# A change to a kernel

A Trainium2 kernel in raw Bass. Each change is traced through the code before it is run; then its result is given, and at the end why.

## The inputs

From the reference program:

~~~python
D_MODEL = 1024
BATCH = 1
SEQ = 1024
DEPTH = 1
D_MIX = D_MODEL
DIFF_WIDTH = D_MIX // 2
DIFF_HEADS = 4
DIFF_QK_DIM = 64
DIFF_V_DIM = DIFF_WIDTH // DIFF_HEADS
NSA_WIDTH = D_MIX - DIFF_WIDTH
NSA_HEADS = 8
NSA_HEAD_DIM = NSA_WIDTH // NSA_HEADS
NSA_KV_HEADS = 2
NSA_GROUP = NSA_HEADS // NSA_KV_HEADS
CMP_BLOCK = 32
CMP_STRIDE = 16
CMP_HIDDEN = 256
SEL_BLOCK = 64
SEL_TOPK = 8
N_LOCAL_BLOCKS = 2
FORCE_BONUS = 1000.0
WINDOW = 512
Q_BLOCK = 128
SEL_Q_BLOCK = 32
RMS_EPS = 1e-6
NEG_BIG = -1e30
COL_DIFF_Q = DIFF_HEADS * 2 * DIFF_QK_DIM
COL_DIFF_K = DIFF_HEADS * 2 * DIFF_QK_DIM
COL_DIFF_V = DIFF_WIDTH
COL_DIFF_Z = DIFF_WIDTH
COL_NSA_Q = NSA_WIDTH
COL_NSA_KV = 6 * NSA_KV_HEADS * NSA_HEAD_DIM
COL_NSA_Z = NSA_WIDTH
COL_NSA_GATE = 3 * NSA_HEADS
IN_COLS = COL_DIFF_Q + COL_DIFF_K + COL_DIFF_V + COL_DIFF_Z + COL_NSA_Q + COL_NSA_KV + COL_NSA_Z + COL_NSA_GATE
D_SSM = D_MODEL
SSM_HEAD_DIM = 64
SSM_HEADS = D_SSM // SSM_HEAD_DIM
SSM_GROUPS = 2
def setup_inputs(seed=0):
    out = dict(first_inputs(seed))
    for name, value in second_inputs(seed + 1).items():
        if name != "x":
            out[name + "_2"] = value
    return out
def setup_inputs(seed=0):
    import zlib
    import numpy as np
    out = dict(_drawn_inputs(seed))
    spreads = {}
    factors = {'norm_g': 2.929,
     'diff_q_norm_g': 5.6,
     'diff_k_norm_g': 7.11,
     'diff_lambda_q1': 64.0,
     'diff_lambda_k2': 3.408,
     'diff_subln_g': 17.455,
     'nsa_q_norm_g': 8.0,
     'nsa_k_norm_g': 8.0,
     'cmp_pos': 4.133,
     'cmp_b1': 8.0,
     'conv_b_2': 105.2,
     'd_skip_2': 200.0,
     'attn_sink_2': 62.125,
     'norm_mix_pre_2': 6.099,
     'a_log_2': 3.181,
     'ssm_norm_2': 29.694,
     'norm_mix_post_2': 22.71,
     'norm_mlp_pre_2': 22.489,
     'norm_mlp_post_2': 26.641}
    for name, (base, spread) in spreads.items():
        noise = np.random.default_rng([zlib.crc32(name.encode()), seed]).standard_normal(out[name].shape)
        drawn = base * np.exp(spread * noise) if base else spread * noise
        out[name] = __import__('jax').numpy.asarray(drawn.astype(out[name].dtype))
    for name, factor in factors.items():
        out[name] = (out[name] * factor).astype(out[name].dtype)
    return out
~~~

## The kernel

This version passes the check below. Parts that the changes do not touch are left out, as marked.

~~~python
import math
from contextlib import ExitStack
import concourse.bass as bass
from concourse import mybir
F32 = mybir.dt.float32
F32R = mybir.dt.float32r
BF16 = mybir.dt.bfloat16
I32 = mybir.dt.int32
ALU = mybir.AluOpType
ACT = mybir.ActivationFunctionType
AX_X = mybir.AxisListType.X
P = 128
SEQ = 1024
DM = 1024
NT = SEQ // P
KT = DM // P
EPS = 1e-6
MASKED = -1e30
# ... lines 19 to 24 left out
HD = 64
CMP_BLOCK, CMP_STRIDE, CMP_HIDDEN = 32, 16, 256
N_CMP = (SEQ - CMP_BLOCK) // CMP_STRIDE + 1
SEL_BLOCK = 64
N_SEL = SEQ // SEL_BLOCK
WINDOW = 512
# ... lines 31 to 33 left out
SSM_HEADS = 16
# ... lines 35 to 37 left out
ATT_HEADS = 16
ATT_KV = 4
WIN2 = 128
C_Z, C_XBC, C_DT, C_Q, C_K, C_V = 0, 1024, 2560, 2592, 3616, 3872
# ... lines 42 to 51 left out
    def at(self, name, kb, shape, dtype):
        self.n += 1
        return self.nc.alloc_sbuf_tensor_at(f"{name}_{self.n}", shape, dtype,
                                            offset=ARENA + CONST_KB * KB + int(kb * KB))
# ... lines 56 to 65 left out
class Chain:
    def __init__(self, eng, sem):
        self.eng, self.sem, self.n = eng, sem, 0
    def link(self, ins):
        ins.then_inc(self.sem, 1)
        self.n += 1
        self.eng.wait_ge(self.sem, self.n)
def f32(ap):
    return ap.bitcast(F32)
def constants_stage(nc, sem, mem, a, S):
    C = {}
# ... lines 77 to 79 left out
    mem.kept = mem.const_at
# ... lines 81 to 86 left out
    pool_s, dve_s = sem("const_pool"), sem("const_dve")
    S["gain1"] = sem("gain1")
    with nc.Block() as block:
        @block.sync
        def _(sp):
            sp.dma_start(C["gain"][:], a["norm_g"][0].partition_broadcast(P)).then_inc(S["gain1"], 16)
        @block.gpsimd
        def _(pool):
            ch = Chain(pool, pool_s)
            nc.gpsimd.iota(it[:], pattern=[[1, SEQ]], base=-(SEQ - P), channel_multiplier=-1).then_inc(pool_s, 1)
            nc.gpsimd.iota(itw[:], pattern=[[1, WINDOW + P]], base=-WINDOW, channel_multiplier=-1).then_inc(pool_s, 1)
            ch.n = 2
            ch.link(nc.gpsimd.memset(C["ident"][:], 0.0))
            ch.link(nc.gpsimd.affine_select(out=C["ident"][:], in_=C["ident"][:], compare_op=ALU.not_equal,
                                            fill=1.0, base=0, pattern=[[-1, P]], channel_multiplier=1))
            ch.link(nc.gpsimd.memset(C["eps"][:], EPS))
            ch.link(nc.gpsimd.memset(one16[:], 1.0))
            ch.link(nc.gpsimd.affine_select(out=one16[:], in_=one16[:], compare_op=ALU.is_ge, fill=0.0,
                                            base=0, pattern=[[1, SEQ]], channel_multiplier=-SEL_BLOCK))
            ch.link(nc.gpsimd.affine_select(out=one16[:], in_=one16[:], compare_op=ALU.is_ge, fill=0.0,
                                            base=SEL_BLOCK - 1, pattern=[[-1, SEQ]], channel_multiplier=SEL_BLOCK))
            ch.link(nc.gpsimd.tensor_copy(C["blk1"][:], one16[:]))
            pool.wait_ge(dve_s, 2)
            ch.link(nc.gpsimd.affine_select(out=C["dist"][:], in_=C["dist"][:], compare_op=ALU.is_ge, fill=MASKED,
                                            base=SEQ - P, pattern=[[-1, SEQ]], channel_multiplier=1))
            ch.link(nc.gpsimd.affine_select(out=C["wdist"][:], in_=C["wdist"][:], compare_op=ALU.is_ge, fill=MASKED,
                                            base=WINDOW, pattern=[[-1, WINDOW + P]], channel_multiplier=1))
            ch.link(nc.gpsimd.affine_select(out=C["wdist"][:], in_=C["wdist"][:], compare_op=ALU.is_gt, fill=MASKED,
                                            base=0, pattern=[[1, WINDOW + P]], channel_multiplier=-1))
        @block.vector
        def _(dve):
            dve.wait_ge(pool_s, 2)
            nc.vector.tensor_copy(C["dist"][:], it[:]).then_inc(dve_s, 1)
# ... lines 120 to 126 stand in the diff
    with nc.Block() as block:
        if load:
            @block.sync
            def _(sp):
                load(sp)
        @block.vector
        def _(dve):
            ch = Chain(dve, dve_chain)
            def lo(t):
# ... lines 136 to 142 stand in the diff
                                            ALU.subtract).then_inc(lo_done, 1)
            for t in range(NT):
                if t >= 2:
                    dve.wait_ge(tr_ready, (t - 1) * halves)
                prep(dve, ch, t, rowbuf[t % 2]).then_inc(rows_ready, 1)
                if t >= 1:
# ... lines 149 to 151 left out
        def _(pe):
            for t in range(NT):
                pe.wait_ge(rows_ready, t + 1)
                for h in range(halves):
                    u = t * halves + h
                    if u >= 8:
                        pe.wait_ge(lo_done, u - 7)
                    for i in range(4):
                        k = 4 * h + i
                        last = nc.tensor.transpose(psum[u % 8][:, i * P:(i + 1) * P],
                                                   rowbuf[t % 2][:, k * P:(k + 1) * P], ident[:])
                    last.then_inc(tr_ready, 1)
        @block.scalar
        def _(act):
            if act_prep:
# ... lines 167 to 177 stand in the diff
        self.act, self.dve, self.frees, self.k_needs = act, dve, frees, k_needs
        self.n_acc = NT if rows else 2 * (ncols // P)
def gemm_stage(nc, sem, name, mem, ring_kb, jobs, psum, pool_jobs=None):
    RAW, RING = 3, 3
    raw = [mem.at(f"{name}raw{i}", ring_kb + 2 * i, [P, 512], F32) for i in range(RAW)]
# ... lines 183 to 187 left out
    act_out, dve_out = sem(name + "_act_out"), sem(name + "_dve_out")
# ... lines 189 to 200 left out
    table = {w: {} for w in ("act", "dve")}
# ... lines 202 to 217 left out
        def _(sp):
            for n, (j, k) in enumerate(steps):
                if n >= RAW:
                    sp.wait_ge(lo_ready, n - RAW + 1)
                for view, c0 in jobs[j].w:
                    src = view(k)
                    dst = c0(raw[n % RAW]) if callable(c0) else raw[n % RAW][:, c0:c0 + src.shape[1]]
                    sp.dma_start(dst, src).then_inc(w_in[n % RAW], 16)
        if pool_jobs:
            @block.gpsimd
            def _(pool):
                pool_jobs(pool, act_out, dve_out, table)
# ... lines 230 to 302 left out
class Take:
    def __init__(self, run, on=lambda a: True):
        self.run, self.on = run, on
def even(a):
    return a % 2 == 0
# ... lines 308 to 313 left out
def w_view(w, col, n):
    return lambda k: w[k * P:(k + 1) * P, col:col + n]
# ... lines 316 to 331 left out
    in_s, pool_s, dve_s, act_s = sem("p1_in"), sem("p1_pool"), sem("p1_dve"), sem("p1_act")
    with nc.Block() as block:
        @block.sync
        def _(sp):
            for n, i in names:
                sp.dma_start(raw[:, i, :], a[n][0].partition_broadcast(P)).then_inc(in_s, 16)
            for i in range(3):
                sp.dma_start(raw[:, 3 + i, :], a["nsa_k_norm_g"][0, i].partition_broadcast(P)).then_inc(in_s, 16)
            for i, n in enumerate(("q1", "k1", "q2", "k2")):
                sp.dma_start(raw[:, 6 + i, :], a["diff_lambda_" + n][0].partition_broadcast(P)).then_inc(in_s, 16)
            sp.dma_start(C["subln"][:], a["diff_subln_g"][0].partition_broadcast(P)).then_inc(in_s, 16)
# ... lines 343 to 389 left out
        def _(act):
            act.wait_ge(dve_s, 20)
            nc.scalar.activation(C["lam"][:, 2:4], C["lam"][:, 0:2], ACT.Exp).then_inc(act_s, 1)
# ... lines 393 to 407 left out
    col = [sum(i.nm for i in items[:n]) for n in range(len(items))]
# ... lines 409 to 411 left out
        blocks = [(m, hl) for hl in range(2 if it.key else 1) for m in range(it.nm)]
# ... lines 413 to 420 left out
        s, blocks = banks[b]
# ... lines 422 to 449 left out
            def evacuate(s):
                for b in range(bank_end[s - 1] if s else 0, bank_end[s]):
                    if b % 2 == 0:
                        act.wait_ge(tr_ready, b + 1)
                        for cols, dst, k in dests(b):
                            nc.scalar.activation(dst, psum[b % 8][:, cols].rearrange("p (m q) -> p m q", m=k),
                                                 ACT.Copy).then_inc(act_ev, 1)
# ... lines 457 to 503 left out
            def evacuate(s):
                for b in range(bank_end[s - 1] if s else 0, bank_end[s]):
                    if b % 2 == 1:
                        dve.wait_ge(tr_ready, b + 1)
                        for cols, dst, k in dests(b):
                            nc.vector.tensor_copy(dst, psum[b % 8][:, cols].rearrange("p (m q) -> p m q", m=k))\
                                .then_inc(dve_ev, 1)
# ... lines 511 to 540 left out
    w2 = mem.at("cw2", 142, [P, 2, 2, HD], F32)
# ... lines 542 to 553 left out
    aev, dev, h_s, hid_s = sem("c_aev"), sem("c_dev"), sem("c_h"), sem("c_hid")
# ... lines 555 to 557 left out
        src = psum[t % 4][p0:p0 + 64, :].rearrange("p (x v q) -> p x v q", x=2, v=2)
# ... lines 559 to 571 left out
        def _(pool):
            for x in range(2):
                for j in range(2):
                    nc.gpsimd.memset(hid[x][j][:], 0.0).then_inc(zero_s, 1)
            nc.gpsimd.memset(vbd[:], 0.0).then_inc(zero_s, 1)
            nc.gpsimd.memset(ones[:], 1.0).then_inc(zero_s, 1)
# ... lines 578 to 695 left out
    s_ready, e_in, e_out, p_ready = sem("cm_s"), sem("cm_ein"), sem("cm_eout"), sem("cm_p")
    t_ready, pT_ready, o_ready, chain = sem("cm_t"), sem("cm_pT"), sem("cm_o"), sem("cm_chain")
    sel_ready, selt_ready, selt_done, o_done = sem("cm_sel"), sem("cm_selt"), sem("cm_seltd"), sem("cm_od")
    one = sem("cm_one")
    with nc.Block() as block:
        @block.gpsimd
        def _(pool):
            nc.gpsimd.memset(imp[:], 0.0).then_inc(one, 1)
# ... lines 704 to 722 left out
                    last = nc.tensor.transpose(psum[2][:, b * P:(b + 1) * P], p2[:, b, :], C["ident"][:])
# ... lines 724 to 742 left out
        def _(act):
            for t in range(NT):
                act.wait_ge(e_in, t + 1)
                nc.scalar.activation(sc[t % B][:], sc[t % B][:], ACT.Exp).then_inc(e_out, 1)
                act.wait_ge(t_ready, t + 1)
                nc.scalar.activation(pT[:], psum[2][:].rearrange("p (b q) -> p b q", b=4), ACT.Copy)\
                    .then_inc(pT_ready, 1)
# ... lines 750 to 811 left out
class Unit:
    def __init__(self, t, q, k_hi, k_lo, k0, table, scale, v, dv, sel, coef, out, add,
                 k1=None, sink=None, out_free=None, out_col=0):
        self.sink, self.out_free = sink, out_free
        self.out_col = out_col
        self.t, self.q, self.k_hi, self.k_lo, self.k0, self.table, self.scale = t, q, k_hi, k_lo, k0, table, scale
        self.v, self.dv, self.sel, self.coef, self.out, self.add = v, dv, sel, coef, out, add
        self.n = ((t + 1 if k1 is None else k1) - k0) * P
        self.kt = self.n // P
def attention_stage(nc, sem, name, mem, C, units, maps, psum2, psum, x_kb, pt_kb, stat_kb, store=None,
                    width=SEQ, slots=4, ahead=2, lag=1):
    XR = slots
    x = [mem.at(f"{name}x", x_kb + width / 256 * i, [P, width], F32) for i in range(XR)]
    pt = [mem.at(f"{name}pt", pt_kb + 2 * i, [P, 4, P], F32) for i in range(4)]
    st = mem.at(f"{name}st", stat_kb, [P, 16, 8], F32)
    s_ready, m_ready, e_ready = sem(name + "_s"), sem(name + "_m"), sem(name + "_e")
    p_ready, t_ready, aev, dev = sem(name + "_p"), sem(name + "_t"), sem(name + "_aev"), sem(name + "_dev")
    o_ready, o_done, chain = sem(name + "_o"), sem(name + "_od"), sem(name + "_chain")
# ... lines 830 to 859 left out
    def evacuate(eng, c, copy, done):
        _, k, n = chunks[c]
        eng.wait_ge(t_ready, c + 1)
        if c >= 4:
            eng.wait_ge(o_ready, chunks[c - 4][0] + 1)
        copy(pt[c % 4][:, 0:n, :], psum[4 + c % 2][:, 0:n * P].rearrange("p (k q) -> p k q", k=n))\
            .then_inc(done, 1)
# ... lines 867 to 869 left out
            def _(sp):
                store(sp, o_done)
# ... lines 872 to 921 left out
            def copy(dst, src):
                return nc.scalar.activation(dst, src, ACT.Copy)
# ... lines 924 to 1008 left out
    rowbuf = [mem.at(f"{name}rb", kb + 4 * i, [P, DM], F32) for i in range(2)]
# ... lines 1010 to 1028 left out
    transposed_stage(nc, sem, name, C["ident"], DM, t_hi, t_lo, rowbuf, prep, psum, load=load, act_prep=act_prep)
# ... lines 1030 to 1049 left out
    psum = [big[:, 512 * i:512 * (i + 1)] for i in range(8)]
# ... lines 1051 to 1059 left out
    hT = [mem.at("hT", 89 + 32 * i, [P, KT, SEQ], F32R) for i in range(2)]
# ... lines 1061 to 1072 left out
    take_z, pool_jobs = silu_store(nc, "g1", sem, zst, {3: 0, 6: 512}, scr_z, None)
# ... lines 1074 to 1127 left out
    units = []
# ... lines 1129 to 1137 left out
    mT = [mem.at("mT", 89 + 32 * i, [P, KT, SEQ], F32R) for i in range(2)]
    zt = [mem.at("zt", 8 * i, [P, DM], F32) for i in range(2)]
    rowbuf = [mem.at("mrow", 73 + 4 * i, [P, DM], F32) for i in range(2)]
# ... lines 1141 to 1194 left out
def params2_stage(nc, sem, mem, a, C, x1_out):
    mem.const_at = mem.kept
# ... lines 1197 to 1211 left out
    in_s, pool_s, act_s, dve_s = sem("p2_in"), sem("p2_pool"), sem("p2_act"), sem("p2_dve")
    with nc.Block() as block:
# ... lines 1214 to 1227 left out
        def _(pool):
# ... lines 1229 to 1233 left out
            for name, fill in (("tri", 0.0), ("trineg", MASKED)):
                for d, sign in ((0, 1), (1, -1)):
                    ch.link(nc.gpsimd.affine_select(out=C[name][:, d, :], in_=C[name][:, d, :], compare_op=ALU.is_ge,
                                                    fill=fill, base=0, pattern=[[sign, P]], channel_multiplier=-sign))
            for d, row in ((0, P - 1), (1, 0)):
                ch.link(nc.gpsimd.affine_select(out=C["edge"][:, d, :], in_=C["edge"][:, d, :],
                                                compare_op=ALU.is_equal, fill=0.0, base=-row, pattern=[[0, P]],
                                                channel_multiplier=1))
            for half in range(2):
                ch.link(nc.gpsimd.affine_select(out=hot[:], in_=hot[:], compare_op=ALU.not_equal, fill=1.0,
                                                base=-SSM_HEADS * half, pattern=[[-1, SSM_HEADS], [0, P]],
                                                channel_multiplier=1))
        @block.scalar
        def _(act):
            act.wait_ge(in_s, 16 * 11)
            nc.scalar.activation(C["nA"][:], C["nA"][:], ACT.Exp).then_inc(act_s, 1)
        @block.vector
        def _(dve):
            dve.wait_ge(act_s, 1)
            nc.vector.tensor_scalar(C["nA"][:], C["nA"][:], -1.0, None, ALU.mult).then_inc(dve_s, 1)
            dve.wait_ge(pool_s, 12)
# ... lines 1255 to 1290 stand in the diff
    diag = mem.at("cdiag", kb + 12, [P, XBC_TILES - ND, CONV, P], F32)
    acc_s, acc_taken, chain = sem("cv_acc"), sem("cv_acc_taken"), sem("cv_chain")
    diag_s, pe_s, pe_taken = sem("cv_diag"), sem("cv_pe"), sem("cv_pe_taken")
    with nc.Block() as block:
        @block.vector
        def _(dve):
            nc.vector.memset(xraw[:, :, 0:2], 0.0).then_inc(chain, 1)
            nc.vector.memset(xraw[:, :, SEQ + 2:SEQ + 4], 0.0).then_inc(chain, 1)
            dve.wait_ge(chain, 2)
            n = 2
            for j0 in range(0, ND, 2):
# ... lines 1302 to 1360 left out
    aev, dev, cb = sem("sp_aev"), sem("sp_dev"), sem("sp_cb")
# ... lines 1362 to 1474 left out
    r_ready, e_ready, g_ready = sem("sd_r"), sem("sd_e"), sem("sd_g")
# ... lines 1476 to 1560 left out
    x_ready, s_ready, st_ready, o_ready, y_done, chain = (sem("ss_x"), sem("ss_s"), sem("ss_st"), sem("ss_o"),
                                                          sem("ss_y"), sem("ss_chain"))
# ... lines 1563 to 1629 left out
def post_stage(nc, sem, name, mem, C, rows, gain_dram, res_dram, out_dram, kb, stored, wait_stored=True):
    R = 4
# ... lines 1632 to 1635 left out
    sq_s, root_s, done, chain = sem(name + "_sq"), sem(name + "_root"), sem(name + "_done"), sem(name + "_chain")
    with nc.Block() as block:
        @block.sync
        def _(sp):
            sp.dma_start(C["gain2"][:], gain_dram.partition_broadcast(P)).then_inc(g_in, 16)
            for t in range(NT):
                if t >= R:
                    sp.wait_ge(done, t - R + 1)
                sp.dma_start(res[t % R][:], res_dram[t * P:(t + 1) * P, :]).then_inc(r_in[t % R], 16)
        @block.scalar
        def _(act):
            for t in range(NT):
                if t:
                    act.wait_ge(sq_s, t)
                nc.scalar.activation(junk[:], rows[:, t, :], ACT.Square, accum_out=stat[:, 0, t:t + 1]).then_inc(sq_s, 1)
# ... lines 1651 to 1653 left out
            for t in range(NT):
                act.wait_ge(done, t + 1)
                act.dma_start(out_dram[t * P:(t + 1) * P, :], rows[:, t, :]).then_inc(stored, 16)
# ... lines 1657 to 1659 left out
        def _(dve):
            ch = Chain(dve, chain)
            dve.wait_ge(root_s, 1)
            ch.link(nc.vector.reciprocal(stat[:, 2, :], stat[:, 1, :]))
            dve.wait_ge(g_in, 16)
            for t in range(NT):
                ch.link(nc.vector.scalar_tensor_tensor(out=rows[:, t, :], in0=rows[:, t, :],
                                                       scalar=stat[:, 2, t:t + 1], in1=C["gain2"][:],
# ... lines 1668 to 1674 stand in the diff
    none = lambda eng, t: None
# ... lines 1676 to 1688 stand in the diff
                                                                              ALU.mult), odd),
                   frees=lambda acc: "act" if even(acc) else "dve")
    k_views = [(lambda k: w[k * P:(k + 1) * P, C_K:C_K + 256].rearrange("p (g d) -> p g d", g=ATT_KV),
                lambda raw, c=c: raw[:, :].rearrange("p (g c d) -> p g c d", g=ATT_KV, c=2)[:, :, c, :])
               for c in range(2)]
    def v_act(e, ch, t, ps, _):
# ... lines 1695 to 1728 stand in the diff
    z_job = lambda j, col: Job(hT, KT, [(w_view(w, col, 512), 0)], 512, True, act=take_z(j), frees=lambda t: "act")
    gemm_stage(nc, sem, "g3", mem, 153,
               [cols_job(lambda j: xraw[:, j, 2:2 + SEQ], 4 * i, C_XBC + 512 * i, 1.0) for i in range(3)]
               + [z_job(3, C_Z), z_job(4, C_Z + 512)], psum, pool_jobs=pool_jobs)
    xT = mem.at("xT", 89, [P, XBC_TILES, SEQ], F32)
    conv_stage(nc, sem, mem, C, xraw, xT, [big[:, 1024 * i:1024 * (i + 1)] for i in range(4)], 137)
    y = mem.at("y", 0, [P, NT, DM], F32)
    Brow = mem.at("Brow", 32, [P, NT, 2 * STATE], F32)
    CBT = mem.at("CBT", 40, [P, NT, SSM_GROUPS, P], F32)
    X = mem.at("Xrow", 48, [P, NT, DM], F32)
    V = {"big": big}
# ... lines 1740 to 1742 left out
    scan_prep_stage(nc, sem, mem, C, dt_raw, xT, X, Brow, CBT, V, psum, 145)
    xskip = mem.at("xskip", 89, [P, NT, DM], F32)
    scan_diag_stage(nc, sem, mem, C, X, CBT, V, y, xskip, psum, 145)
    scan_state_stage(nc, sem, mem, C, X, Brow, xT, V, y, psum, 145, 161)
# ... lines 1747 to 1751 left out
    with nc.Block() as block:
        @block.sync
        def _(sp):
            sp.dma_start(C["gain"][:], a["ssm_norm_2"][0].partition_broadcast(P)).then_inc(g_in, 16)
            for t in range(NT):
                if t >= 4:
                    sp.wait_ge(gated, t - 3)
                sp.dma_start(zt[t % 4][:], scr_z[t * P:(t + 1) * P, :]).then_inc(z_in[t % 4], 16)
            sp.wait_ge(g_in, 16)
        @block.vector
        def _(dve):
            for t in range(NT):
                dve.wait_ge(z_in[t % 4], 16 * (t // 4 + 1))
                nc.vector.tensor_tensor(y[:, t, :], y[:, t, :], zt[t % 4][:], ALU.mult).then_inc(gated, 1)
        @block.scalar
        def _(act):
            for t in range(NT):
# ... lines 1769 to 1771 left out
                nc.scalar.activation(junk[:], y[:, t, :], ACT.Square, accum_out=stat[:, 0, t:t + 1]).then_inc(sq_s, 1)
            act.wait_ge(sq_s, NT)
            nc.scalar.activation(stat[:, 1, :], stat[:, 0, :], ACT.Sqrt, scale=1.0 / DM, bias=C["eps"][:])\
                .then_inc(root_s, 1)
    mT = [mem.at("m2T", 57 + 64 * i, [P, 2 * KT, SEQ], F32R) for i in range(2)]
    rowbuf = [mem.at("m2rb", 32 + 4 * i, [P, DM], F32) for i in range(2)]
    stat2 = mem.at("ystat2", 40, [P, NT], F32)
    cp = sem("yg_cp")
    with nc.Block() as block:
        @block.vector
        def _(dve):
            nc.vector.reciprocal(stat2[:], stat[:, 1, :]).then_inc(cp, 1)
# ... lines 1784 to 1799 stand in the diff
               [Job(mT, 2 * KT, [(w_view(wo, c * 512, 512), 0)], 512, True,
                    **copy_rows(nc, lambda t, c=c: mix[:, t, c * 512:(c + 1) * 512])) for c in range(2)], psum)
    x2_out = sem("x2_out", pool_dma=True)
    post_stage(nc, sem, "p3", mem, C, mix, a["norm_mix_post_2"][0], x1_dram, x2_dram, 60, x2_out, wait_stored=False)
    end_part(nc, used)
    hT = [mem.at("h3T", 57 + 32 * i, [P, KT, SEQ], F32R) for i in range(2)]
# ... lines 1806 to 1809 left out
    def gain_loaded(eng, t):
        if t == 0:
            eng.wait_ge(g_in2, 16)
    norm_transposed(nc, sem, "n3", mem, C, lambda t: mix[:, t, :], hT[0], hT[1], psum, 121, load_gain, gain_loaded)
# ... lines 1814 to 1819 left out
    def up_job(g, half):
# ... lines 1821 to 1823 left out
        def run_act(act, ch, acc, ps, ctx):
            j, act_out, dve_out, table = ctx
            i = first + acc
            if i >= 3:
                pj, pa = (j, acc - 3) if acc >= 3 else (up_jobs[up_jobs.index(j) - 1], acc + 5)
                act.wait_ge(dve_out, table["dve"][pj, pa])
# ... lines 1830 to 1843 left out
        rows = wd[g * 1024:(g + 1) * 1024, :]
# ... lines 1845 to 1859 left out
    post_stage(nc, sem, "p4", mem, C, yo, a["norm_mlp_post_2"][0], x2_dram, out[0], 60, S["out"])
def semaphores(nc, used):
    def sem(name, pool_dma=False):
        s = nc.alloc_semaphore(name)
        if not pool_dma:
            used.append(s)
        return s
    return sem
def end_part(nc, used):
    with nc.Block() as block:
        @block.sync
        def _(sp):
            for s in used:
                sp.sem_clear(s)
    for s in used:
        nc.release_semaphore(s)
    used.clear()
def build(nc, a, out):
    mem = Mem(nc)
    S = {}
    used = []
    S["out"] = nc.alloc_semaphore("out_stored")
    sem = semaphores(nc, used)
    with ExitStack() as ctx:
        big_t = ctx.enter_context(nc.psum_tensor("banks", [P, 4096], F32))
# ... lines 1885 to 1897 stand in the diff
        "d_skip_2", "ssm_norm_2", "attn_sink_2", "w_out_2", "norm_mix_post_2", "norm_mlp_pre_2", "w_up_2",
        "w_down_2", "norm_mlp_post_2"]
def kernel(**inputs):
    import numpy as _np
    import concourse.bacc as _bacc
# ... lines 1903 to 1913 left out
~~~

## The check

Each version is built for the chip and then run in the instruction-level simulator with its race detector on. The run must end, and the outputs must be finite and agree with the reference within bounds. A version can fail by a data race, a semaphore race, a deadlock, NaN or inf, wrong values, a read of memory that it has not written, or a refusal by the build. The simulator fills memory that was never written with NaN and refuses most reads of bytes that still belong to an earlier tile. The race detector takes semaphore waits and drains, with what follows from them, as order. Queue order serves between TensorE's matmuls and transposes, except in the row-tile case below; on another engine it does not order a compute instruction's write after an earlier compute instruction's read, whatever the distance. It also counts as data races, when nothing orders them, two engines on one PSUM bank and 32-partition quadrant, reads included; two matmuls from different row tiles of one tiling mode into one bank and quadrant; and two Pool instructions in which different Q7 cores both read or both write the same 16 partitions, the cores being counted from each operand's start partition. A wait on an engine's compute instruction covers its earlier compute instructions. Most reads of SBUF or PSUM bytes last written under another tensor's name are refused, padding included.

## Change 1, to the kernel above

~~~diff
--- before.py
+++ after.py
@@ -120,7 +120,7 @@
             nc.vector.tensor_copy(C["wdist"][:], itw[:]).then_inc(dve_s, 1)
     return C
 def transposed_stage(nc, sem, name, ident, n_cols, t_hi, t_lo, rowbuf, prep, psum, load=None, act_prep=None,
-                     k0=0):
+                     act_after=None, pool_work=None):
     halves = n_cols // 512
     rows_ready, tr_ready = sem(name + "_rows"), sem(name + "_tr")
     hi_done, lo_done, dve_chain = sem(name + "_hi"), sem(name + "_lo"), sem(name + "_chain")
@@ -136,7 +136,7 @@
                 for h in range(halves):
                     u = t * halves + h
                     dve.wait_ge(hi_done, u + 1)
-                    k = k0 + 4 * h
+                    k = 4 * h
                     nc.vector.tensor_tensor(t_lo[:, k:k + 4, t * P:(t + 1) * P],
                                             psum[u % 8][:].rearrange("p (k q) -> p k q", k=4),
                                             f32(t_hi[:, k:k + 4, t * P:(t + 1) * P]),
@@ -167,11 +167,17 @@
                 act_prep(act)
             for u in range(NT * halves):
                 t, h = divmod(u, halves)
-                k = k0 + 4 * h
+                k = 4 * h
                 act.wait_ge(tr_ready, u + 1)
                 nc.scalar.activation(t_hi[:, k:k + 4, t * P:(t + 1) * P],
                                      psum[u % 8][:].rearrange("p (k q) -> p k q", k=4),
                                      ACT.Copy).then_inc(hi_done, 1)
+                if act_after and h == halves - 1:
+                    act_after(act, t)
+        if pool_work:
+            @block.gpsimd
+            def _(pool):
+                pool_work(pool)
 class Job:
     def __init__(self, A, nk, w, ncols, rows, act=None, dve=None, frees=None, k_needs=None):
         self.A, self.nk, self.w, self.ncols, self.rows = A, nk, w, ncols, rows
@@ -1255,36 +1261,249 @@
             nc.vector.tensor_copy(C["hot"][:], hot[:]).then_inc(dve_s, 1)
             nc.vector.tensor_copy(C["identr"][:], C["ident"][:]).then_inc(dve_s, 1)
             nc.vector.tensor_copy(C["trinegr"][:], C["trineg"][:]).then_inc(dve_s, 1)
-def window2_tables(nc, sem, mem, kb, tmp_kb):
+def slope2(h):
+    return 2.0 ** (-8.0 * (h + 1) / ATT_HEADS)
+def window2_tables(nc, sem, mem, tab_kb, small_kb, tmp_kb):
     n = 3 * P
-    tab = mem.at("wtab", kb, [P, ATT_HEADS, n], F32)
+    T = {"tab": mem.at("wtab", tab_kb, [P, n], BF16), "nsink": mem.at("wnsink", small_kb, [P, ATT_HEADS], F32),
+         "qscale": mem.at("wqscale", small_kb + 0.0625, [P, ATT_HEADS // 2], F32)}
     ramp = mem.at("wramp", tmp_kb, [P, n], I32)
-    base = mem.at("wbase", tmp_kb + 2, [P, n], F32)
-    neg = mem.at("wneg", tmp_kb + 4, [P, n], F32)
-    pool_s, dve_s = sem("wt_pool"), sem("wt_dve")
+    base = mem.at("wbase", tmp_kb + 1.5, [P, n], F32)
+    neg = mem.at("wneg", tmp_kb + 3, [P, n], F32)
+    T["ready"] = sem("wt_chain")
+    def build(pool, sink):
+        ch = Chain(pool, T["ready"])
+        for j in range(ATT_HEADS // 2):
+            for half in range(2):
+                ch.link(nc.gpsimd.memset(T["qscale"][64 * half:64 * half + 64, j:j + 1],
+                                         0.125 / slope2(2 * j + half)))
+        ch.link(nc.gpsimd.iota(ramp[:], pattern=[[1, n]], base=-P, channel_multiplier=-1))
+        ch.link(nc.gpsimd.tensor_copy(base[:], ramp[:]))
+        ch.link(nc.gpsimd.tensor_scalar(neg[:], base[:], -1.0, None, ALU.mult))
+        ch.link(nc.gpsimd.affine_select(out=base[:], in_=base[:], compare_op=ALU.is_ge, fill=0.0,
+                                        base=P, pattern=[[-1, n]], channel_multiplier=1))
+        ch.link(nc.gpsimd.affine_select(out=neg[:], in_=neg[:], compare_op=ALU.is_ge, fill=0.0,
+                                        base=-P, pattern=[[1, n]], channel_multiplier=-1))
+        ch.link(nc.gpsimd.tensor_tensor(base[:], base[:], neg[:], ALU.add))
+        ch.link(nc.gpsimd.affine_select(out=base[:], in_=base[:], compare_op=ALU.is_ge, fill=MASKED,
+                                        base=0, pattern=[[1, n]], channel_multiplier=-1))
+        ch.link(nc.gpsimd.affine_select(out=base[:], in_=base[:], compare_op=ALU.is_ge, fill=MASKED,
+                                        base=2 * P, pattern=[[-1, n]], channel_multiplier=1))
+        ch.link(nc.gpsimd.tensor_copy(T["tab"][:], base[:]))
+        ch.link(nc.gpsimd.tensor_scalar(T["nsink"][:], sink, -1.0, None, ALU.mult))
+    T["build"] = build
+    return T
+def window2_stage(nc, sem, mem, ident, qT, k_hi, k_lo, v2, T, q_kb, x_kb, pt_kb, y_kb, st_kb, psum, scr_yT):
+    X, AHEAD, LAG, PT, Y, R = 12, 2, 2, 4, 4, 8
+    G = ATT_HEADS // 4
+    NG = NT * G
+    tab, nsink = T["tab"], T["nsink"]
+    qs = [mem.at("w2qs", q_kb + 8 * i, [P, ATT_HEADS, P], F32R) for i in range(2)]
+    x = [mem.at("w2x", x_kb + 1.5 * i, [P, 3 * P], F32) for i in range(X)]
+    pt = [mem.at("w2pt", pt_kb + 2 * i, [P, 4, P], F32) for i in range(PT)]
+    yt = [mem.at("w2yt", y_kb + i, [P, 2, P], F32) for i in range(Y)]
+    low = mem.at("w2low", st_kb, [P, R, 4], F32)
+    tot = mem.at("w2tot", st_kb + 0.125, [P, R, 4], F32)
+    sk = mem.at("w2sk", st_kb + 0.25, [P, R, 2, 4], F32)
+    q_hi, q_lo = sem("w2_qhi"), sem("w2_qlo")
+    s_ready, m_ready, e_ready, p_ready = sem("w2_s"), sem("w2_m"), sem("w2_e"), sem("w2_p")
+    d_ready, k_ready, sum_ready = sem("w2_d"), sem("w2_k"), sem("w2_sum")
+    t_ready, aev, dev, v_ready = sem("w2_t"), sem("w2_aev"), sem("w2_dev"), sem("w2_v")
+    o_act, o_dve = sem("w2_oact"), sem("w2_odve")
+    y_st = [sem(f"w2_yst{i}") for i in range(Y)]
+    def keys(w):
+        t = w // G
+        return max(0, t - 1), min(NT, t + 2)
+    def width(w):
+        k0, k1 = keys(w)
+        return (k1 - k0) * P
+    blocks = [(w, k) for w in range(NG) for k in range(*keys(w))]
+    end = [sum(width(v) // P for v in range(w + 1)) for w in range(NG)]
+    def of_group(w):
+        return range(end[w - 1] if w else 0, end[w])
+    def on_act(c):
+        return c % 3 == 0
+    def taken(c):
+        return sum(1 for b in range(c + 1) if on_act(b) == on_act(c))
+    def wait_copied(eng, c):
+        eng.wait_ge(aev if on_act(c) else dev, taken(c))
+    def evacuate(eng, c, copy, done):
+        eng.wait_ge(t_ready, c + 1)
+        if c >= PT:
+            eng.wait_ge(v_ready, c - PT + 1)
+        copy(pt[c % PT][:], psum[4 + c % 2][:].rearrange("p (h q) -> p h q", h=4)).then_inc(done, 1)
+    def half(h, other=0):
+        at = 64 * ((h + other) % 2)
+        return slice(at, at + 64)
+    def out_place(w, odd_heads):
+        rows = slice(64 * odd_heads, 64 * odd_heads + 64)
+        return yt[w % Y][rows, :, :], \
+            psum[6 + w % 2][rows, :].rearrange("p (i c q) -> p i c q", c=2, q=P)[:, :, odd_heads, :]
     with nc.Block() as block:
+        @block.sync
+        def _(sp):
+            for w in range(NG):
+                t, g = divmod(w, G)
+                sp.wait_ge(o_act, w + 1)
+                sp.wait_ge(o_dve, w + 1)
+                sp.dma_start(scr_yT[:, 2 * g:2 * g + 2, t * P:(t + 1) * P], yt[w % Y][:]).then_inc(y_st[w % Y], 16)
+            for i in range(Y):
+                sp.wait_ge(y_st[i], 16 * NG // Y)
+        @block.tensor
+        def _(pe):
+            def score(w, i):
+                t, g = divmod(w, G)
+                u = 4 * w + i
+                k0, k1 = keys(w)
+                cols = slice(k0 * P, k1 * P)
+                if g == 0 and i == 0:
+                    pe.wait_ge(q_lo, 2 * (t + 1))
+                if u >= 4:
+                    pe.wait_ge(m_ready, u - 3)
+                out = psum[i][:, 0:width(w)]
+                nc.tensor.matmul(out, qs[t % 2][:, 4 * g + i, :], k_hi[:, g, cols], start=True, stop=False)
+                nc.tensor.matmul(out, qs[t % 2][:, 4 * g + i, :], k_lo[:, g, cols], start=False, stop=True)\
+                    .then_inc(s_ready, 1)
+            def transposes(c):
+                w, k = blocks[c]
+                j = k - keys(w)[0]
+                if j == 0:
+                    pe.wait_ge(p_ready, 4 * w + 4)
+                if c >= 2:
+                    wait_copied(pe, c - 2)
+                for i in range(4):
+                    last = nc.tensor.transpose(psum[4 + c % 2][:, i * P:(i + 1) * P],
+                                               x[(4 * w + i) % X][:, j * P:(j + 1) * P], ident[:])
+                last.then_inc(t_ready, 1)
+            def values(c):
+                w, k = blocks[c]
+                k0, k1 = keys(w)
+                wait_copied(pe, c)
+                if k == k0 and w >= 2:
+                    pe.wait_ge(o_act, w - 1)
+                    pe.wait_ge(o_dve, w - 1)
+                nc.tensor.matmul(psum[6 + w % 2][:, :],
+                                 v2[:, k, w % G * HD:(w % G + 1) * HD].unsqueeze(1).to_broadcast([P, 2, HD]),
+                                 pt[c % PT][:].rearrange("p h q -> p (h q)"),
+                                 start=(k == k0), stop=(k == k1 - 1)).then_inc(v_ready, 1)
+            for w in range(AHEAD):
+                for i in range(4):
+                    score(w, i)
+            for w in range(NG):
+                todo = list(of_group(w))
+                for i in range(4):
+                    if w + AHEAD < NG:
+                        score(w + AHEAD, i)
+                    if i >= 1 and i <= len(todo):
+                        c = todo[i - 1]
+                        transposes(c)
+                        if c >= LAG:
+                            values(c - LAG)
+            for c in range(end[-1] - LAG, end[-1]):
+                values(c)
+        @block.scalar
+        def _(act):
+            def queries_hi(t):
+                if t >= 2:
+                    act.wait_ge(s_ready, ATT_HEADS * (t - 1))
+                for h in range(2):
+                    nc.scalar.activation(qs[t % 2][half(h), h:ATT_HEADS:2, :], qT[half(h), :, t * P:(t + 1) * P],
+                                         ACT.Copy).then_inc(q_hi, 1)
+            def exponent(w, i):
+                u = 4 * w + i
+                act.wait_ge(m_ready, u + 1)
+                if i == 0 and w >= R:
+                    act.wait_ge(p_ready, 4 * (w - R) + 4)
+                nc.scalar.activation(x[u % X][:, 0:width(w)], x[u % X][:, 0:width(w)], ACT.Exp, scale=-1.0,
+                                     bias=low[:, w % R, i:i + 1], accum_out=tot[:, w % R, i:i + 1])\
+                    .then_inc(e_ready, 1)
+                if i == 3:
+                    act.wait_ge(d_ready, w + 1)
+                    nc.scalar.activation(sk[:, w % R, 1, :], sk[:, w % R, 0, :], ACT.Exp).then_inc(k_ready, 1)
+            def output(w):
+                act.wait_ge(v_ready, end[w])
+                if w >= Y:
+                    act.wait_ge(y_st[w % Y], 16 * (w // Y))
+                nc.scalar.activation(*out_place(w, 0), ACT.Copy).then_inc(o_act, 1)
+            queries_hi(0)
+            for w in range(AHEAD):
+                for i in range(4):
+                    exponent(w, i)
+            for w in range(NG):
+                if w % G == 0 and w // G + 1 < NT:
+                    queries_hi(w // G + 1)
+                todo = list(of_group(w))
+                for i in range(4):
+                    if w + AHEAD < NG:
+                        exponent(w + AHEAD, i)
+                    if i >= 1 and i <= len(todo) and on_act(todo[i - 1]):
+                        evacuate(act, todo[i - 1], lambda d, s: nc.scalar.activation(d, s, ACT.Copy), aev)
+                    if i == 3 and w >= 1:
+                        output(w - 1)
+            output(NG - 1)
         @block.gpsimd
         def _(pool):
-            nc.gpsimd.iota(ramp[:], pattern=[[1, n]], base=-P, channel_multiplier=-1).then_inc(pool_s, 1)
-            ch = Chain(pool, pool_s)
-            ch.n = 1
-            pool.wait_ge(dve_s, 3)
-            ch.link(nc.gpsimd.affine_select(out=base[:], in_=base[:], compare_op=ALU.is_ge, fill=MASKED,
-                                            base=0, pattern=[[1, n]], channel_multiplier=-1))
-            ch.link(nc.gpsimd.affine_select(out=base[:], in_=base[:], compare_op=ALU.is_ge, fill=MASKED,
-                                            base=2 * P, pattern=[[-1, n]], channel_multiplier=1))
+            def queries_lo(t):
+                pool.wait_ge(q_hi, 2 * t + 2)
+                for h in range(2):
+                    nc.gpsimd.tensor_tensor(qs[t % 2][half(h, 1), h:ATT_HEADS:2, :], qT[half(h), :, t * P:(t + 1) * P],
+                                            f32(qs[t % 2][half(h), h:ATT_HEADS:2, :]), ALU.subtract).then_inc(q_lo, 1)
+            for w in range(NG):
+                if w % G == 0 and w // G + 1 < NT:
+                    queries_lo(w // G + 1)
+                pool.wait_ge(k_ready, w + 1)
+                pool.wait_ge(e_ready, 4 * w + 4)
+                nc.gpsimd.tensor_tensor(tot[:, w % R, :], tot[:, w % R, :], sk[:, w % R, 1, :], ALU.add)\
+                    .then_inc(sum_ready, 1)
+                pool.wait_ge(sum_ready, w + 1)
+                for i in range(4):
+                    u = 4 * w + i
+                    nc.gpsimd.tensor_scalar(x[u % X][:, 0:width(w)], x[u % X][:, 0:width(w)], tot[:, w % R, i:i + 1],
+                                            None, ALU.divide).then_inc(p_ready, 1)
         @block.vector
         def _(dve):
-            ch = Chain(dve, dve_s)
-            dve.wait_ge(pool_s, 1)
-            ch.link(nc.vector.tensor_copy(base[:], ramp[:]))
-            ch.link(nc.vector.tensor_scalar(neg[:], base[:], -1.0, None, ALU.mult))
-            ch.link(nc.vector.tensor_tensor(base[:], base[:], neg[:], ALU.min))
-            dve.wait_ge(pool_s, 3)
-            for h in range(ATT_HEADS):
-                nc.vector.tensor_scalar(tab[:, h, :], base[:], 2.0 ** (-8.0 * (h + 1) / ATT_HEADS), None,
-                                        ALU.mult).then_inc(dve_s, 1)
-    return tab
+            def bias_max(w, i):
+                t, g = divmod(w, G)
+                u = 4 * w + i
+                k0, k1 = keys(w)
+                dve.wait_ge(s_ready, u + 1)
+                if u >= X and i == 0:
+                    dve.wait_ge(t_ready, end[w - X // 4])
+                if w >= R and i == 0:
+                    dve.wait_ge(e_ready, 4 * (w - R) + 4)
+                nc.vector.tensor_tensor_reduce(out=x[u % X][:, 0:width(w)], in0=psum[i][:, 0:width(w)],
+                                               in1=tab[:, (k0 - t + 1) * P:(k1 - t + 1) * P],
+                                               scale=-slope2(4 * g + i), scalar=nsink[:, 4 * g + i:4 * g + i + 1],
+                                               op0=ALU.add, op1=ALU.min,
+                                               accum_out=low[:, w % R, i:i + 1]).then_inc(m_ready, 1)
+                if i == 3:
+                    dve.wait_ge(m_ready, u + 1)
+                    if w >= R:
+                        dve.wait_ge(k_ready, w - R + 1)
+                    nc.vector.tensor_tensor(sk[:, w % R, 0, :], low[:, w % R, :], nsink[:, 4 * g:4 * g + 4],
+                                            ALU.subtract).then_inc(d_ready, 1)
+            def output(w):
+                dve.wait_ge(v_ready, end[w])
+                if w >= Y:
+                    dve.wait_ge(y_st[w % Y], 16 * (w // Y))
+                nc.vector.tensor_copy(*out_place(w, 1)).then_inc(o_dve, 1)
+            dve.wait_ge(q_hi, 2)
+            for h in range(2):
+                nc.vector.tensor_tensor(qs[0][half(h, 1), h:ATT_HEADS:2, :], qT[half(h), :, 0:P],
+                                        f32(qs[0][half(h), h:ATT_HEADS:2, :]), ALU.subtract).then_inc(q_lo, 1)
+            for w in range(AHEAD):
+                for i in range(4):
+                    bias_max(w, i)
+            for w in range(NG):
+                todo = list(of_group(w))
+                for i in range(4):
+                    if w + AHEAD < NG:
+                        bias_max(w + AHEAD, i)
+                    if i >= 1 and i <= len(todo) and not on_act(todo[i - 1]):
+                        evacuate(dve, todo[i - 1], nc.vector.tensor_copy, dev)
+                    if i == 3 and w >= 1:
+                        output(w - 1)
+            output(NG - 1)
 def conv_stage(nc, sem, mem, C, xraw, xT, psum2, kb):
     ND = 7
     acc = [mem.at("cacc", kb + 4 * i, [P, SEQ], F32) for i in range(3)]
@@ -1668,7 +1887,7 @@
                                                        op0=ALU.mult, op1=ALU.mult))
                 dve.wait_ge(r_in[t % R], 16 * (t // R + 1))
                 nc.vector.tensor_tensor(rows[:, t, :], rows[:, t, :], res[t % R][:], ALU.add).then_inc(done, 1)
-def second_block(nc, sem, mem, a, C, S, big, x1, x1_dram, scr_z, scr_y, x2_dram, out, used):
+def second_block(nc, sem, mem, a, C, S, big, x1, x1_dram, scr_z, scr_yT, x2_dram, out, used):
     psum = [big[:, 512 * i:512 * (i + 1)] for i in range(8)]
     params2_stage(nc, sem, mem, a, C, S["x1_out"])
     hT = [mem.at("h2T", 89 + 32 * i, [P, KT, SEQ], F32R) for i in range(2)]
@@ -1676,13 +1895,33 @@
     norm_transposed(nc, sem, "n2", mem, C, lambda t: x1[:, t, :], hT[0], hT[1], psum, 57, None, none)
     w = a["w_in_2"][0]
     qT = mem.at("q2T", 0, [P, ATT_HEADS // 2, SEQ], F32)
-    kT = mem.at("k2T", 32, [P, ATT_KV, SEQ], F32)
-    v2 = mem.at("v2", 48, [P, NT, ATT_KV * HD], F32)
-    dt_raw = mem.at("dt_raw", 184, [P, NT, 2 * SSM_HEADS], F32)
-    def cols_job(dst, j0, col, scale, wv=None):
+    kT = [mem.at("k2T", 32 + 16 * i, [P, ATT_KV, SEQ], F32R) for i in range(2)]
+    v2 = mem.at("v2", 64, [P, NT, ATT_KV * HD], F32)
+    dt_raw = mem.at("dt_raw", 88, [P, NT, 2 * SSM_HEADS], F32)
+    T = window2_tables(nc, sem, mem, 183, 183.75, 171)
+    qscale = T["qscale"]
+    def q_place(acc, j0):
+        return qT[:, j0 + acc // 2, (acc % 2) * 512:(acc % 2 + 1) * 512]
+    def q_job(j0, col):
+        def q_act(act, ch, acc, ps, _):
+            act.wait_ge(T["ready"], ATT_HEADS)
+            return nc.scalar.activation(q_place(acc, j0), ps[:, :], ACT.Copy,
+                                        scale=qscale[:, j0 + acc // 2:j0 + acc // 2 + 1])
+        def q_dve(dve, ch, acc, ps, _):
+            dve.wait_ge(T["ready"], ATT_HEADS)
+            return nc.vector.tensor_scalar(q_place(acc, j0), ps[:, :], qscale[:, j0 + acc // 2:j0 + acc // 2 + 1],
+                                           None, ALU.mult)
+        return Job(hT, KT, [(w_view(w, col, 512), 0)], 512, False,
+                   act=Take(q_act, even), dve=Take(q_dve, odd),
+                   frees=lambda acc: "act" if even(acc) else "dve")
+    def k_place(i, acc):
+        return kT[i][:, acc // 2, (acc % 2) * 512:(acc % 2 + 1) * 512]
+    def k_lo(e, ch, acc, ps, _):
+        return nc.vector.tensor_tensor(k_place(1, acc), ps[:, :], f32(k_place(0, acc)), ALU.subtract)
+    def cols_job(dst, j0, col, scale):
         def place(acc):
             return dst(j0 + acc // 2)[:, (acc % 2) * 512:(acc % 2 + 1) * 512]
-        return Job(hT, KT, wv or [(w_view(w, col, 512), 0)], 512, False,
+        return Job(hT, KT, [(w_view(w, col, 512), 0)], 512, False,
                    act=Take(lambda e, ch, acc, ps, _: nc.scalar.activation(place(acc), ps[:, :], ACT.Copy, scale=scale),
                             even),
                    dve=Take(lambda e, ch, acc, ps, _: nc.vector.tensor_scalar(place(acc), ps[:, :], scale, None,
@@ -1695,34 +1934,14 @@
         ch.link(nc.scalar.activation(v2[:, t, :], ps[:, 0:256], ACT.Copy))
         return nc.scalar.activation(dt_raw[:, t, :], ps[:, 256:288], ACT.Copy)
     gemm_stage(nc, sem, "g2", mem, 153,
-               [cols_job(lambda j: qT[:, j, :], 0, C_Q, 0.125), cols_job(lambda j: qT[:, j, :], 4, C_Q + 512, 0.125),
-                cols_job(lambda j: kT[:, j, :], 0, None, 1.0, k_views),
+               [q_job(0, C_Q), q_job(4, C_Q + 512),
+                Job(hT, KT, k_views, 512, False,
+                    act=Take(lambda e, ch, acc, ps, _: nc.scalar.activation(k_place(0, acc), ps[:, :], ACT.Copy)),
+                    dve=Take(k_lo), frees=lambda acc: "dve"),
                 Job(hT, KT, [(w_view(w, C_V, 256), 0), (w_view(w, C_DT, 32), 256)], 288, True, act=Take(v_act),
-                    frees=lambda t: "act")], psum)
-    tab = window2_tables(nc, sem, mem, 56, 153)
-    yt = [mem.at("yt", 171 + 4 * i, [P, DM], F32) for i in range(2)]
-    y_st = [sem(f"y_st{i}") for i in range(2)]
-    def free(t, h):
-        return (lambda dve: dve.wait_ge(y_st[t % 2], 16 * (t // 2))) if h == 0 and t >= 2 else None
-    units = []
-    for t in range(NT):
-        k0, k1 = max(0, t - 1), min(NT, t + 2)
-        for h in range(ATT_HEADS):
-            half = slice(64 * (h % 2), 64 * (h % 2) + 64)
-            units.append(Unit(t, lambda i, h=h, t=t, half=half: qT[half, h // 2, t * P:(t + 1) * P],
-                              lambda i, keys, h=h, half=half: kT[half, h // 4, keys], None, k0,
-                              tab[:, h, (k0 - t + 1) * P:(k1 - t + 1) * P], 1.0,
-                              lambda k, h=h: v2[:, k, (h // 8) * 2 * HD:(h // 8 + 1) * 2 * HD], 2 * HD, None, None,
-                              yt[t % 2][:, h * HD:(h + 1) * HD], False, k1=k1, sink=C["sink"][:, h:h + 1],
-                              out_free=free(t, h), out_col=h // 4 % 2 * HD))
-    def store(sp, o_done):
-        for t in range(NT):
-            sp.wait_ge(o_done, ATT_HEADS * (t + 1))
-            sp.dma_start(scr_y[t * P:(t + 1) * P, :], yt[t % 2][:]).then_inc(y_st[t % 2], 16)
-        for i in range(2):
-            sp.wait_ge(y_st[i], 16 * NT // 2)
-    attention_stage(nc, sem, "w2", mem, C, units, 1, [big[:, 0:1024], big[:, 1024:2048]], psum, 80, 153, 167,
-                    store=store, width=3 * P, slots=6, ahead=4, lag=2)
+                    frees=lambda t: "act")], psum,
+               pool_jobs=lambda pool, act_out, dve_out, table: T["build"](pool, C["sink"][:]))
+    window2_stage(nc, sem, mem, C["ident"], qT, kT[0], kT[1], v2, T, 72, 153, 171, 179, 184, psum, scr_yT)
     xraw = mem.at("xraw", 0, [P, XBC_TILES, SEQ + 4], F32)
     zst = [mem.at("z2st", 171 + 2 * i, [P, 512], F32) for i in range(4)]
     take_z, pool_jobs = silu_store(nc, "g3", sem, zst, {3: 0, 4: 512}, scr_z, None)
@@ -1784,16 +2003,24 @@
     def prep_y(dve, ch, t, row):
         return nc.vector.scalar_tensor_tensor(out=row[:], in0=y[:, t, :], scalar=stat2[:, t:t + 1], in1=C["gain"][:],
                                               op0=ALU.mult, op1=ALU.mult)
-    transposed_stage(nc, sem, "m2", C["ident"], DM, mT[0], mT[1], rowbuf, prep_y, psum)
-    yl = [mem.at("yl", 4 * i, [P, DM], F32) for i in range(NT)]
-    y_in = [sem(f"yl_in{t}") for t in range(NT)]
+    YL = 4
+    yl = [mem.at("yl", 41 + 4 * i, [P, SEQ], F32) for i in range(YL)]
+    y_in, yl_hi, yl_lo = [sem(f"yl_in{i}") for i in range(YL)], sem("yl_hi"), sem("yl_lo")
     def load_y(sp):
-        for t in range(NT):
-            sp.dma_start(yl[t][:], scr_y[t * P:(t + 1) * P, :]).then_inc(y_in[t], 16)
-    def prep_a(dve, ch, t, row):
-        dve.wait_ge(y_in[t], 16)
-        return nc.vector.tensor_copy(row[:], yl[t][:])
-    transposed_stage(nc, sem, "m3", C["ident"], DM, mT[0], mT[1], rowbuf, prep_a, psum, load=load_y, k0=KT)
+        for k in range(KT):
+            if k >= YL:
+                sp.wait_ge(yl_lo, k - YL + 1)
+            sp.dma_start(yl[k % YL][:], scr_yT[:, k, :]).then_inc(y_in[k % YL], 16)
+    def y_high(act, k):
+        act.wait_ge(y_in[k % YL], 16 * (k // YL + 1))
+        nc.scalar.activation(mT[0][:, KT + k, :], yl[k % YL][:], ACT.Copy).then_inc(yl_hi, 1)
+    def y_low(pool):
+        for k in range(KT):
+            pool.wait_ge(yl_hi, k + 1)
+            nc.gpsimd.tensor_tensor(mT[1][:, KT + k, :], yl[k % YL][:], f32(mT[0][:, KT + k, :]),
+                                    ALU.subtract).then_inc(yl_lo, 1)
+    transposed_stage(nc, sem, "m2", C["ident"], DM, mT[0], mT[1], rowbuf, prep_y, psum, load=load_y, act_after=y_high,
+                     pool_work=y_low)
     mix = mem.at("mix", 18, [P, NT, DM], F32)
     wo = a["w_out_2"][0]
     gemm_stage(nc, sem, "g4", mem, 0,
@@ -1885,13 +2112,13 @@
         big = big_t[:, :]
         x1_dram = nc.dram_tensor("x1_scratch", (SEQ, DM), F32, kind="Internal").ap()
         scr_z = nc.dram_tensor("z_scratch", (SEQ, DM), F32, kind="Internal").ap()
-        scr_y = nc.dram_tensor("y_scratch", (SEQ, DM), F32, kind="Internal").ap()
+        scr_yT = nc.dram_tensor("yT_scratch", (P, KT, SEQ), F32, kind="Internal").ap()
         x2_dram = nc.dram_tensor("x2_scratch", (SEQ, DM), F32, kind="Internal").ap()
         C = constants_stage(nc, sem, mem, a, S)
         params1_stage(nc, sem, mem, a, C)
         x1 = first_block(nc, sem, mem, a, C, S, big, x1_dram, scr_z)
         end_part(nc, used)
-        second_block(nc, sem, mem, a, C, S, big, x1, x1_dram, scr_z, scr_y, x2_dram, out, used)
+        second_block(nc, sem, mem, a, C, S, big, x1, x1_dram, scr_z, scr_yT, x2_dram, out, used)
 _INS = ["x", "norm_g", "w_in", "diff_q_norm_g", "diff_k_norm_g", "diff_lambda_q1", "diff_lambda_k1",
         "diff_lambda_q2", "diff_lambda_k2", "diff_subln_g", "nsa_q_norm_g", "nsa_k_norm_g", "cmp_pos", "cmp_w1",
         "cmp_b1", "cmp_w2", "w_out", "norm_mix_pre_2", "w_in_2", "conv_w_2", "conv_b_2", "dt_bias_2", "a_log_2",
~~~

### Trace

1. Hunks in order.
   - `transposed_stage`: drops `k0`, adds `act_after` and `pool_work`.
   - `window2_tables`: a bf16 `tab`, plus `nsink` and `qscale`, all built by Pool during g2.
   - `window2_stage`: new. Scores use PSUM banks 0-3, transposes 4-5, values 6-7. Twelve `x` slots, four `pt`, four `yt`, two `qs`, eight statistic slots.
   - `second_block`: `kT` becomes an F32R pair, `v2` moves to 64, `dt_raw` to 88, and new q and k jobs appear.
   - The m2 stage loads the transposed scratch directly. `scr_y` becomes `scr_yT`.

2. Space during the attention, in KiB: `qT` 0-32, `kT` 32-64, `v2` 64-72, `qs` 72-88, `dt_raw` 88-89, `x` 153-171 (12 x 1.5), `pt` 171-179, `yt` 179-183. `tab` takes 768 bytes to 183.75, `nsink` 64 bytes, `qscale` 32 bytes. The statistics take 184-184.5. Nothing overlaps. Whether the unseen `V` tensors touch 88-89 cannot be told, since those lines are left out.

3. Tables. `base` becomes min(d, 0) and `neg` becomes min(-d, 0), so their sum is -|d|. Kept values reach -128, which bf16 holds exactly. The sixteen `qscale` memsets come first on `T["ready"]`, so `act.wait_ge(T["ready"], ATT_HEADS)` means exactly those, and every step is linked.

4. Arithmetic. `x = -slope*(s + tab)`, and `low` is the minimum against `-sink`, so it equals minus the maximum. Exp with scale -1 and bias `low` gives exp(L - max). The sink term `low - nsink` is sink - max. Head 0 of `qs` holds hi in rows 0-63 and lo in rows 64-127, while `k_views` puts the same key in both halves, so the product is (hi+lo)·k. The values agree with the intent.

5. Can `pe.wait_ge(q_lo, 2)` be met by Pool's increments instead of Vector's? Pool's `queries_lo(1)` needs `q_hi >= 4`. ACT issues `queries_hi(1)` after eight exponents, which need `m_ready` 8 and hence scores that already passed `q_lo >= 2`. The wait at t=0 can only see Vector's two.

6. Slots of `x`: group 3 (u=12) reuses group 0's slots and waits `t_ready >= end[0]` = 2. The first groups have two blocks each, so all transposes of group 0 are done. Group 31 waits end[28] likewise. Bank i is rewritten only after `m_ready >= u-3`, the reduction of the previous tenant. Statistics at w=8 wait e_ready 4, p_ready 4 and k_ready 1, which cover their readers.

7. Banks 4-5: `transposes(c)` waits for the copy of c-2, and the copy of c waits `v_ready >= c-3` before overwriting `pt`. Banks 6-7: the first `values` of w waits outputs of w-2. ACT reads rows 0-63 and Vector rows 64-127, which are separate quadrants; the PSUM page of the Trainium skill keeps engines apart by bank and quadrant, so this pair is clear.

8. Deadlock: values of group w-1 end at most two blocks later, at i=2 of group w on PE. Outputs of w-1 are asked for at i=3 on ACT and Vector, after the copies PE needs there. No cycle appears.

9. Pool's neighbours in the attention. At w=0 the queue holds `queries_lo(1)` h=0, h=1, then the `tot` addition of 128 partitions. The h=0 instruction writes `qs` rows `half(h, 1)` = 64-127, reading 0-63; h=1 reads 64-127 and writes 0-63. Each spans 64 partitions. Counted from each operand's start, cores 0-3 serve rows 64-127 there. The addition starts at partition 0, so cores 4-7 serve rows 64-127, reading and writing them.

10. Is there an order between these? `queries_lo` increments `q_lo`, on which only PE waits. Pool then does `pool.wait_ge(k_ready, w + 1)` and `pool.wait_ge(e_ready, 4 * w + 4)`: for w=0 the values 1 and 4. Those come from ACT's group-0 exponents, issued before `queries_hi(1)`, and so cannot depend on `q_lo` 4. Nothing else intervenes. The GPSIMD page states that consecutive Pool instructions are no barrier between Q7 cores, so cores 4-7 may run the addition while cores 0-3 still work on rows 64-127.

11. A middle trip: at w=4 the four divides of w=3 (128 partitions) precede `queries_lo(2)`, which waits only `q_hi >= 6`. ACT's `queries_hi(2)` waits `s_ready >= 16`, the scores of groups 0-3, which do not need the last divides. The same pairing stands unordered from the other side. It recurs up to `queries_lo(7)` at w=24. The bytes are different tensors, but the check counts different cores both reading or both writing the same 16 partitions. That is met here.

12. Is `queries_lo` h=0 against h=1 also such a pair? Each touches a given half with cores 0-3 only, so no. The `qscale` memsets that start at 64 have a link after each and are ordered.

13. m2 stage. `yl` at 41-57 lies between `stat2` and `mT`. The load of k=4 waits `yl_lo >= 1`, which follows `yl_hi` and therefore ACT's read. `y_low` runs on 128 partitions throughout. Row p of slice 2g+i is head 4g+2i+p//64, matching the weight rows.

14. Order of g2's key job between `k_place(0, acc)` and `k_lo` sits in left-out gemm lines. That stays open.

15. Weighing: values, slots and banks hold. The one fault is Pool's half-height subtraction beside full-height Pool work without a wait on `q_lo`. It lies on every schedule, first at w=0. The forecast is a data race, with the remaining doubt on whether the detector asks for shared bytes too.

Verdict before the run: it fails with a data race (chance of passing: 29 in 100).

### Result

The version was refused by the build.

~~~text
AssertionError: matmul: the stationary operand (lhsT) lowers to [[2048, 128], [0, 2], [1, 64]], which must be a [K, M] pattern with exactly one free dimension (got 3 dims including the partition dim); slice or rearrange lhsT so its free dims merge (the compiler back end: "RHS AP can only have one free dimension")
  line 1944, in second_block: window2_stage(nc, sem, mem, C["ident"], qT, kT[0], kT[1], v2, T, 72, 153, 171, 179, 184, psum, scr_yT)
  line 1352, in window2_stage: @block.tensor
  line 1401, in _: values(c - LAG)
  line 1385, in values: nc.tensor.matmul(psum[6 + w % 2][:, :],
~~~

## Trying a fix

The message names the stationary operand of the matmul in `values`, printed in full. `v2` holds NT * ATT_KV * HD = 2048 elements per partition, giving [2048, 128]; `unsqueeze(1).to_broadcast([P, 2, HD])` adds [0, 2] before [1, 64]. A zero step cannot merge with the 64-element run, so two free dimensions remain. The change's new `values` line brought this in; the other printed new operands have one. The product must reach rows 0-63 and 64-127. Two matmuls with the plain 64-column slice supply that; a doubled `v2` would take 64-80 and run into `qs` at 72. The count stays one `v_ready` per block. Steps 9 to 11 also hold: `queries_lo` needs completed divides before it and its own `q_lo` count after it, so Pool gets both waits.

~~~diff
--- before.py
+++ after.py
@@ -1383,8 +1383,10 @@
                     pe.wait_ge(o_act, w - 1)
                     pe.wait_ge(o_dve, w - 1)
-                nc.tensor.matmul(psum[6 + w % 2][:, :],
-                                 v2[:, k, w % G * HD:(w % G + 1) * HD].unsqueeze(1).to_broadcast([P, 2, HD]),
-                                 pt[c % PT][:].rearrange("p h q -> p (h q)"),
-                                 start=(k == k0), stop=(k == k1 - 1)).then_inc(v_ready, 1)
+                for h in range(2):
+                    last = nc.tensor.matmul(psum[6 + w % 2][half(h), :],
+                                            v2[:, k, w % G * HD:(w % G + 1) * HD],
+                                            pt[c % PT][:].rearrange("p h q -> p (h q)"),
+                                            start=(k == k0), stop=(k == k1 - 1))
+                last.then_inc(v_ready, 1)
             for w in range(AHEAD):
                 for i in range(4):
@@ -1451,5 +1453,8 @@
             for w in range(NG):
                 if w % G == 0 and w // G + 1 < NT:
+                    if w:
+                        pool.wait_ge(p_ready, 4 * w)
                     queries_lo(w // G + 1)
+                    pool.wait_ge(q_lo, 2 * (w // G + 2))
                 pool.wait_ge(k_ready, w + 1)
                 pool.wait_ge(e_ready, 4 * w + 4)
~~~

Each stationary slice now has one free dimension of 64. The two outputs lie in different quadrants with the same row tile, so each `start` clears only its own bits, and the second matmul's increment covers both. Pool's waits count its own earlier work and Vector's first two increments, so they can be met. The risk is an fp32 matmul placed at partition 64, and the scalar, Pool and Vector blocks, which the build had not reached. Chance of passing: 70 in 100.

The patched version was refused by the build.

~~~text
AssertionError: tensor_scalar on nc.gpsimd: op0=divide and op1=bypass must each be one of bypass, add, subtract, mult, max, min, is_equal, is_gt, is_ge, is_le, is_lt, the Pool engine's TENSOR_SCALAR op set (neuron-cc: NCC_IXCG966 "Instruction engine check failed (Pool)"; a bit-vector op pair is a Vector-engine-only form there, NCC_IBIR766). not_equal and the bit-vector ops run on nc.vector.tensor_scalar; divide, pow, mod and abs_max on neither engine's tensor_scalar
  line 2126, in build: second_block(nc, sem, mem, a, C, S, big, x1, x1_dram, scr_z, scr_yT, x2_dram, out, used)
  line 1949, in second_block: window2_stage(nc, sem, mem, C["ident"], qT, kT[0], kT[1], v2, T, 72, 153, 171, 179, 184, psum, scr_yT)
  line 1446, in window2_stage: @block.gpsimd
  line 1466, in _: nc.gpsimd.tensor_scalar(x[u % X][:, 0:width(w)], x[u % X][:, 0:width(w)], tot[:, w % R, i:i + 1],
~~~

### A second try, on top of the first

The first fault is gone: the tensor block with the split `values` was built, and the build stopped at a second fault that it had hidden, in the Pool block. Whether the Pool waits were needed is not shown by this run. The message says that `nc.gpsimd.tensor_scalar` has no divide and that neither engine's `tensor_scalar` has. The change's line `None, ALU.divide).then_inc(p_ready, 1)` asks for it, in the softmax normalisation; no other printed line does. A repair needs 1/`tot` first and then a multiply, which Pool may do. `nc.vector.reciprocal` is already used here, so Vector inverts the four sums of group w. On `sum_ready` Pool's addition makes 2w+1, for which Vector waits, and the reciprocal makes 2w+2, for which Pool waits. It must precede Vector's first `evacuate` of group w, whose transposes need `p_ready`.

~~~diff
--- before.py
+++ after.py
@@ -1461,9 +1461,9 @@
                 nc.gpsimd.tensor_tensor(tot[:, w % R, :], tot[:, w % R, :], sk[:, w % R, 1, :], ALU.add)\
                     .then_inc(sum_ready, 1)
-                pool.wait_ge(sum_ready, w + 1)
+                pool.wait_ge(sum_ready, 2 * w + 2)
                 for i in range(4):
                     u = 4 * w + i
                     nc.gpsimd.tensor_scalar(x[u % X][:, 0:width(w)], x[u % X][:, 0:width(w)], tot[:, w % R, i:i + 1],
-                                            None, ALU.divide).then_inc(p_ready, 1)
+                                            None, ALU.mult).then_inc(p_ready, 1)
         @block.vector
         def _(dve):
@@ -1501,4 +1501,6 @@
                     bias_max(w, i)
             for w in range(NG):
+                dve.wait_ge(sum_ready, 2 * w + 1)
+                nc.vector.reciprocal(tot[:, w % R, :], tot[:, w % R, :]).then_inc(sum_ready, 1)
                 todo = list(of_group(w))
                 for i in range(4):
~~~

Multiply is in Pool's listed set. The increments of `sum_ready` strictly alternate, and the addition of group w needs only Vector work issued before its trip w, so no cycle forms. The slot of `tot` is rewritten after `p_ready`, which follows the reciprocal. No semaphore or space is added. Left at risk are Vector's `tensor_tensor_reduce`, not yet reached by the build, the placement at partition 64, and the first simulated run of the whole. Chance of passing: 72 in 100.

The patched version passed the check.

The run confirms that the build takes the split `values` and the multiply, and that the patched version, which was not run on a chip, agrees with the reference. The patch cures both refusals. No run tested the Pool waits alone: try 1's "Steps 9 to 11 also hold" is false for step 11, so the `p_ready` wait is redundant: the wait on `q_hi` inside `queries_lo` already gives that order. Vector's trip w now waits for group w's sums, and `values` takes two matmuls per block.

## Why change 1 failed

The messages supply both rules. Outside `perf_mode=DoubleRow`, a stationary operand must lower to a [K, M] pattern with exactly one free dimension, and here the zero step of count 2 ahead of the unit step of count 64 does not merge. The second rule is that Pool's `tensor_scalar` takes only its listed ops, and divide is not one of them.

On a chip. The build refuses this version, so no program exists and nothing reaches a chip.

The trace in hindsight. No step examined the stationary operand of `values`. Step 7 read `values` only for waits and banks, and step 4 did the arithmetic only as far as the exponentials and the sink term. Step 13's row mapping leaned on the duplication unchecked. No step asked whether Pool's `tensor_scalar` has divide either; steps 9 to 11 read the divides only for cores and order.

The Pool pair of step 10 was never run unpatched. Its core counting fits the stated check, and no wait that covers the half-height subtraction stands between it and the `tot` addition. In the patched version `pool.wait_ge(q_lo, 2 * (w // G + 2))` orders them.

Step 11 is false, though, that the divides of w=3 stand unordered before `queries_lo(2)`. Before `queries_hi(2)` ACT evacuates block 6, whose `t_ready` comes after PE's wait for `p_ready` 16. So `q_hi >= 6` already implies those divides, and an ACT copy in the last group before each later `queries_hi` does the same. Step 15 called the Pool fault "The one fault", while two refusals by the build come before any race can be found.

To carry over. When a change gives a matmul a broadcast or rearranged stationary operand, write out its step and count pairs and check that the free dims merge into one, before looking at any ordering. When it moves arithmetic to another engine, check that the engine has the op.
